# A change to a kernel

A Trainium2 kernel in raw Bass. Each change is traced through the code before it is run; then its result is given, and at the end why.

## The inputs

From the reference program:

~~~python
D_MODEL = 2048
BATCH = 1
SEQ = 256
DEPTH = 1
MIX_WIDTH = D_MODEL
DIFF_WIDTH = MIX_WIDTH // 2
MLA_WIDTH = MIX_WIDTH - DIFF_WIDTH
DIFF_HEAD_DIM = 64
DIFF_V_DIM = 2 * DIFF_HEAD_DIM
DIFF_HEADS = DIFF_WIDTH // DIFF_V_DIM
DIFF_ROT_DIM = DIFF_HEAD_DIM // 4
ROPE_THETA = 500000.0
LAMBDA_INIT_STD = 0.1
MLA_V_DIM = 128
MLA_HEADS = MLA_WIDTH // MLA_V_DIM
MLA_NOPE_DIM = 128
MLA_ROPE_DIM = 64
MLA_ROPE_THETA = 10000.0
Q_LORA_RANK = D_MODEL // 4
KV_LORA_RANK = D_MODEL // 8
D_FF = 4 * D_MODEL
Q_BLOCK = 128
NORM_EPS = 1e-6
N_MOD = 6
DIFF_Q_COLS = DIFF_HEADS * 2 * DIFF_HEAD_DIM
DIFF_K_COLS = DIFF_HEADS * 2 * DIFF_HEAD_DIM
DIFF_V_COLS = DIFF_HEADS * DIFF_V_DIM
IN_COLS = DIFF_Q_COLS + DIFF_K_COLS + DIFF_V_COLS + Q_LORA_RANK + KV_LORA_RANK + MLA_ROPE_DIM
HEAD_DIM = 128
MOBA_HEADS = 8
MOBA_BLOCK = 256
MOBA_TOPK = 3
DSA_HEADS = 8
IDX_HEADS = 16
IDX_DIM = 64
DSA_TOPK_MAX = 256
D_FF_2 = 4 * D_MODEL
ROPE_THETA_2 = 10000.0
Q_CHUNK = 32
RMS_EPS = 1e-6
def setup_inputs(seed=0):
    out = dict(first_inputs(seed))
    for name, value in second_inputs(seed + 1).items():
        if name != "x":
            out[name + "_2"] = value
    return out
def setup_inputs(seed=0):
    import zlib
    import numpy as np
    out = dict(_drawn_inputs(seed))
    spreads = {}
    factors = {'g_norm_mix': 5.476,
     'lambda_q1': 3.966,
     'lambda_k1': 5.527,
     'lambda_q2': 8.0,
     'lambda_k2': 8.0,
     'g_diff_sub': 4.765,
     'g_q_a': 8.0,
     'g_kv_a': 6.742,
     'g_norm_ffn': 2.827,
     'g_pre_mix_2': 2.905,
     'g_post_mix_2': 16.339,
     'g_pre_ffn_2': 49.662,
     'g_post_ffn_2': 89.151}
    for name, (base, spread) in spreads.items():
        noise = np.random.default_rng([zlib.crc32(name.encode()), seed]).standard_normal(out[name].shape)
        drawn = base * np.exp(spread * noise) if base else spread * noise
        out[name] = __import__('jax').numpy.asarray(drawn.astype(out[name].dtype))
    for name, factor in factors.items():
        out[name] = (out[name] * factor).astype(out[name].dtype)
    return out
~~~

## The kernel

This version passes the check below. Parts that the changes do not touch are left out, as marked.

~~~python
from contextlib import ExitStack
import numpy as np
import concourse.bass as bass
from concourse import mybir
ALU = mybir.AluOpType
ACT = mybir.ActivationFunctionType
AX = mybir.AxisListType
F32 = mybir.dt.float32
F32R = mybir.dt.float32r
I32 = mybir.dt.int32
P = 128
D = 2048
S = 256
QT = S // P
KT = D // P
# ... lines 16 to 20 left out
FF = 4 * D
QUARTERS = FF // D
# ... lines 23 to 30 left out
CK = 2
NC = 512
CHUNK = CK * NC
FULL, HALF = KT // CK, KT // CK // 2
# ... lines 35 to 52 left out
    first, chunk, group = {}, 0, 0
    for name, groups, chunks in phases:
        first[name] = (chunk, group)
        chunk, group = chunk + chunks, group + groups
# ... lines 57 to 106 left out
def build(nc, A, out, at):
    first = plan()
# ... lines 109 to 117 left out
    with ctx:
        def sb(name, shape, dt=F32):
            return ctx.enter_context(nc.sbuf_tensor(name, shape, dt))
        def sem(name):
            return ctx.enter_context(nc.semaphore(name))
        xT = sb("xT", [P, KT, S])
        acts = sb("acts", [P, KT, 2 * S], F32R)
# ... lines 125 to 145 left out
        f_acts = sb("f_acts", [P, KT, 2 * S], F32R)
        ps = ctx.enter_context(nc.psum_tensor("ps", [P, 8, 512], F32))
# ... lines 148 to 151 left out
        halves = lambda x: x.rearrange("p (a n) -> p a n", a=2) if len(x.shape) == 2 else x.rearrange("p k (a n) -> p k a n", a=2)
        natural = lambda x: x.rearrange("p (n a) -> p a n", a=2) if len(x.shape) == 2 else x.rearrange("p k (n a) -> p k a n", a=2)
# ... lines 154 to 182 left out
        stat_piece = [sq_sum, cross[:, :, :], sq_piece[0], sq_sum]
# ... lines 184 to 196 left out
        consts_landed, x_landed, out_stored = sem("consts_landed"), sem("x_landed"), sem("out_stored")
        raw_landed = [sem(f"raw_landed{i}") for i in range(RAW)]
        start_landed = [sem(f"start_landed{i}") for i in range(START)]
        ada_landed = [[sem(f"ada_landed{e}{i}") for i in range(ADA)] for e in range(2)]
        gate_landed = [sem(f"gate_landed{i}") for i in range(3)]
        late_landed = [[sem(f"late_landed{e}{i}") for i in range(ADA)] for e in range(2)]
# ... lines 203 to 208 stand in the diff
        SUMMED = {seg: k + 1 for k, seg in enumerate((4, 5, 6, 7, 8, 9, 10, 11))}
        SUM_BANK = {4: 5, 5: 4, 6: 5, 7: 6, 8: 6, 9: 4, 10: 6, 11: 4}
        TURN_BANK = {4: 7, 5: 7, 6: 4, 7: 5, 8: 7, 9: 4, 10: 7, 11: 7}
        SUM_ROWS = {4: proj[:, 8:10, :], 8: proj[:, 48:50, :], 9: work[:, 0, 0:NC], 10: work[:, 0, 0:NC], 11: work[:, 2, 0:NC]}
        SUM_ROWS.update({5 + k: proj[:, 48 + 2 * k:50 + 2 * k, :] for k in range(3)})
        SUM_ROWS = {seg: v if seg in (9, 10, 11) else v.rearrange("p a n -> p (a n)") for seg, v in SUM_ROWS.items()}
        scale_tiles = ([ada_ring[u][:, :] for u in range(2)]
                      + [proj[:, 8 + 4 * k:12 + 4 * k, :].rearrange("p t n -> p (t n)") for k in range(4)])
        scale_landed = [sem(f"scale_landed{i}") for i in range(6)]
        pair_landed = [sem(f"pair_landed{i}") for i in range(PAIRS)]
        vecs_turned, vecs_ready, silu_exp = (sem(n) for n in ("vecs_turned", "vecs_ready", "silu_exp"))
        lam_exp_in, lam_exp, lam_row, lam_spread, lam_ready = (sem(n) for n in ("lam_exp_in", "lam_exp", "lam_row", "lam_spread", "lam_ready"))
        pos_ready, pos_spread, pos_copied, pool_step, angle_ready, sin_ready = (
            sem(n) for n in ("pos_ready", "pos_spread", "pos_copied", "pool_step", "angle_ready", "sin_ready"))
        x_turned, x_ready = sem("x_turned"), sem("x_ready")
        dve_link = sem("dve_link")
        sq_ready, sq_added, sum_spread, normed, n_hi, acts_ready = (
            sem(n) for n in ("sq_ready", "sq_added", "sum_spread", "normed", "n_hi", "acts_ready"))
        mean_ready, root_taken = sem("mean_ready"), sem("root_taken")
        rows_block, turned_block, mods_block = sem("rows_block"), sem("turned_block"), sem("mods_block")
        y_cleared = sem("y_cleared")
        stat_copied = sem("stat_copied")
        stat_ready, stat_read, rs_diagonal, rs_spread = (sem(n) for n in ("stat_ready", "stat_read", "rs_diagonal", "rs_spread"))
        x_updated = sem("x_updated")
        shift_step, shift_roped = sem("shift_step"), sem("shift_roped")
        turned, rope_step, roped, scored, masked, row_max, neg_max, exp_done, inv_sum, second_scaled, probs_ready = (
            sem(n) for n in ("turned", "rope_step", "roped", "scored", "masked", "row_max", "neg_max", "exp_done",
                             "inv_sum", "second_scaled", "probs_ready"))
        p_turned, pT_ready, pv_done, o_stored = (sem(n) for n in ("p_turned", "pT_ready", "pv_done", "o_stored"))
        dn_sq, dn_sum, dn_diagonal, dn_spread, dn_normed, dn_hi = (
            sem(n) for n in ("dn_sq", "dn_sum", "dn_diagonal", "dn_spread", "dn_normed", "dn_hi"))
        o_hi, o_split = sem("o_hi"), sem("o_split")
        wi_turned, wi_copied, ix_scored, ix_relu, ix_summed = (
            sem(n) for n in ("wi_turned", "wi_copied", "ix_scored", "ix_relu", "ix_summed"))
        y_turned, y_copied = sem("y_turned"), sem("y_copied")
# ... lines 244 to 255 left out
        half_landed = [sem(f"half_landed{i}") for i in range(RING)]
        half_used = sem("half_used")
# ... lines 258 to 280 left out
        def reach(t):
            return (t + 1) * P
        def step_out(i):
            return step_banks(i, 0).rearrange("p b (j n) -> p (b j) n", n=S)
        def out_banks(g, tiles=4):
            return ps[:, 2 * (g % 2):2 * (g % 2) + 2, :].rearrange("p b (j n) -> p (b j) n", n=S)[:, 0:tiles, :]
        def wide_banks(g):
            base = "ff1" if g < first["qk2a"][1] else "ff2"
            b = 4 * ((g - first[base][1]) % 2)
            return ps[:, b:b + 4, :]
        OUT1 = [(4 * h + q, q, HALF * h + c) for h in range(2) for q in range(4) for c in range(HALF)]
        out1_first = {g: min(p for p, (h, q, c) in enumerate(OUT1) if h == g) for g, q, c in OUT1}
        out1_last = {g: max(p for p, (h, q, c) in enumerate(OUT1) if h == g) for g, q, c in OUT1}
        out1_done = [max(p for p, (h, r, c) in enumerate(OUT1) if r == q) for q in range(4)]
        BATCHES = QT * IDX_HEADS // 4
        def index_batches(g):
            return {} if not 1 <= g <= BATCHES // 2 else {1: 2 * g - 2, 6: 2 * g - 1}
# ... lines 298 to 304 stand in the diff
            count += {"mix": 3}.get(name, 0)
        def pieces_of(name):
            tiles = norm_tiles[name]
            if name == "mix":
                return [(t, t + 2) for t in range(0, KT, 2)]
            if tiles < KT:
                return [(0, tiles)]
            return [(0, 1), (1, 2), (2, 4), (4, 8), (8, 12), (12, 16)]
        norm_tiles = dict(NORMS)
        split0, count = {}, 0
        for name, tiles in NORMS:
            if name in SPLIT_NORMS:
                split0[name] = count
                count += len(pieces_of(name))
# ... lines 319 to 324 stand in the diff
        def _(sp):
            def load(dst, src):
                sp.dma_start(dst, src).then_inc(consts_landed, 16)
            load(consts[:, :], A["consts"])
            for k, rows in enumerate(VEC_ROWS):
# ... lines 330 to 347 left out
            def chunk(n, d, *parts):
                if n >= RAW:
                    sp.wait_ge(lo_ready, n - RAW + 1 + d)
                for dst, src in parts:
                    sp.dma_start(dst, src).then_inc(raw_landed[n % RAW], 16)
# ... lines 353 to 450 left out
            feed_forward("ff1", tiled["w_ff1"], tiled["w_ff2"])
# ... lines 452 to 465 left out
            feed_forward("ff2", tiled["w_ff1_2"], tiled["w_ff2_2"])
# ... lines 467 to 473 left out
        def _(pool):
# ... lines 475 to 517 left out
            for k, inv in enumerate(("inv_m", "inv_d")):
                link(nc.gpsimd.tensor_scalar(ang[0], pos, const(inv), None, ALU.mult))
                for s, lead in enumerate((0.25, 0.0)):
# ... lines 521 to 524 left out
                    src = ang[0]
                    for c in (c1, c2, c3):
                        link(nc.gpsimd.tensor_scalar(ang[2], ang[1], -c, None, ALU.mult))
                        link(nc.gpsimd.tensor_tensor(a, src, ang[2], ALU.add))
                        src = a
# ... lines 530 to 557 left out
        def _(act):
# ... lines 559 to 566 left out
            def group(n, g, per=FULL, d=0, dg=0, kind="plain", up=0, dup=0, tile=None, batches={}, after={}):
                for c in range(per):
                    split_chunk(n + c + SPLIT, d)
                    if c in after:
                        after[c]()
                    if c in batches:
                        index_relu(batches[c])
                if kind == "up":
                    act.wait_ge(acts_ready, split_done["ffn" if up < 4 * QUARTERS else "preffn"])
                    act.wait_ge(weights_used, n + per + d)
                    act.wait_ge(group_out, g + dg)
                    nc.scalar.activation(halves(cross[:, :, :]), natural(wide_banks(g)[:, :, 0:S]), ACT.Copy).then_inc(first_copied, 1)
                    act.wait_ge(squared, up + 1 + dup)
                    nc.scalar.activation(f_acts[:, tile, 0:S], cross[:, :, :], ACT.Copy).then_inc(ff_hi, 1)
                if kind == "gate":
                    act.wait_ge(weights_used, n + per + d)
                    act.wait_ge(group_out, g)
                    nc.scalar.activation(halves(cross[:, :, :]), natural(out_banks(g)), ACT.Exp, scale=-1.0).then_inc(gate_exp, 1)
# ... lines 585 to 591 left out
            def square(name, q, src):
# ... lines 593 to 595 left out
                dst = sq_piece[q % 2] if q else sq_sum
                nc.scalar.activation(dst[:, 0:b - a, :], src[:, a:b, :], ACT.Square).then_inc(sq_ready, 1)
            def loop(phase, pairs, per=FULL, kind="plain"):
                n0, g0 = first[phase]
                with act.Fori(0, pairs) as i:
                    for u in range(2):
                        group(n0 + u * per, g0 + u, per, i * (2 * per), i * 2, kind=kind)
            def piece_square(name, q, src):
# ... lines 604 to 609 stand in the diff
            def warm_root():
                nc.scalar.activation(work[:, 6, 1000:1002], ones[:, 0:2], ACT.Sqrt)
            def squared_groups(phase, name, src, g1=0, warm=False):
                n0, g0 = first[phase]
                for q in range(4):
                    after = {4: warm_root} if warm and q == 2 else {}
# ... lines 616 to 621 stand in the diff
            def root(dst, mean):
                roots[0] += 1
                act.wait_ge(mean_ready, roots[0])
                nc.scalar.activation(dst, mean, ACT.Sqrt).then_inc(root_taken, 1)
            def norm_root():
                root(rstd, rstd2)
            def norm_split(name, tile0=0, shift=None, tmp=norm_tmp):
                for q, (a, b) in enumerate(pieces_of(name)):
                    act.wait_ge(normed, split0[name] + q + 1)
                    if shift is None:
                        nc.scalar.activation(acts[:, tile0 + a:tile0 + b, 0:S], tmp[:, a:b, :], ACT.Copy).then_inc(n_hi, 1)
# ... lines 633 to 756 left out
            def mla_hi(i):
                act.wait_ge(pv_done, KINDS["mla"][0] + i + 1)
                nc.scalar.activation(acts[:, 8 + 4 * i:12 + 4 * i, 0:S], mla_out(i), ACT.Copy).then_inc(o_hi, 1)
# ... lines 760 to 776 left out
            def heads_hi(i):
                act.wait_ge(weights_used, first["moba"][0] - FULL + 2 * i + 2)
                act.wait_ge(o_stored, 4 + i + 1)
                nc.scalar.activation(acts[:, 4 * i:4 * i + 4, 0:S], proj[:, QUERY[i]:QUERY[i] + 4, :], ACT.Copy).then_inc(o_hi, 1)
            def gated_hi(q):
                n0, g0 = first["dsa"]
                act.wait_ge(weights_used, n0 if q < 2 else n0 + 3 * HALF + 2 * (q - 1))
                act.wait_ge(group_out, g0 + q + 1)
                nc.scalar.activation(acts[:, 4 * q:4 * q + 4, 0:S], proj[:, GATE[q]:GATE[q] + 4, :], ACT.Copy).then_inc(o_hi, 1)
            def output_square(q):
                act.wait_ge(group_out, first["out1"][1] + OUT1[out1_done[q]][0] + 1)
                piece_square("ffn", q, xT)
# ... lines 789 to 792 left out
            hooks.update({out1_done[q] + 1: lambda q=q: output_square(q) for q in range(3)})
            hooks[18] = warm_root
            hooks[27] = lambda: copy_sums(4)
            for p in range(len(OUT1)):
# ... lines 797 to 803 stand in the diff
            norm_split("ffn", shift=3)
            def feed_forward(phase, up0, name, src):
                n0, g0 = first[phase]
                def up_groups(n, g, k, dn, dg, dk):
                    with act.Fori(0, 2) as i:
                        for u in range(2):
                            group(n + FULL * u, g + u, FULL, dn + i * (2 * FULL), dg + i * 2, kind="up", up=k + u, dup=dk + i * 2,
# ... lines 811 to 879 left out
        def _(dve):
# ... lines 881 to 893 left out
            def ada(u, n, place, d=0, dcol=None, pairs=0):
# ... lines 895 to 898 left out
                if s < 8:
                    tile = inner_ring[e][u]
                    dve.wait_ge(ada_landed[e][u], 16 * ((n - 5 * KT) // 2 + 1) + pairs * 16)
# ... lines 902 to 912 left out
                V.scalar_tensor_tensor(part, tile[:, :].unsqueeze(1), col, part, ALU.mult, ALU.add).then_inc(ada_used, 1)
# ... lines 914 to 918 left out
            def finish_row(seg):
                dve.wait_ge(seg_reduced, seg - 1)
                b = VEC["b_ada"] + seg * KT
# ... lines 922 to 928 stand in the diff
                        split_chunk(n + c + SPLIT, d)
                    for h in range(c * ada_steps // per, (c + 1) * ada_steps // per):
                        ada(h % ADA, *adas[h // ADA])
                    if middle is not None and c == MIDDLE + 1:
                        middle()
                    if c in after:
# ... lines 935 to 941 stand in the diff
                if out_first or middle_out:
                    split_chunk(n + per - 1 + SPLIT, d)
            def plain(dst):
                def run(left):
                    V.tensor_copy(halves(dst), natural(left)).then_inc(group_out, 1)
                return run
            def values(dst):
                def run(left):
                    V.tensor_copy(halves(dst), natural(left.rearrange("p (t j) n -> p t (j n)", t=QT))).then_inc(group_out, 1)
                return run
            def residual(tiles, gate):
                def run(left):
# ... lines 954 to 959 stand in the diff
                    dve.wait_ge(first_copied, k + 1 + dk)
                    V.tensor_tensor(halves(cross[:, :, :]), halves(cross[:, :, :]), natural(left[:, :, S:2 * S]), ALU.add).then_inc(ff_summed, 1)
                    dve.wait_ge(ff_summed, k + 1 + dk)
                    V.scalar_tensor_tensor(cross[:, :, :], cross[:, :, :], 0.0, cross[:, :, :], ALU.max, ALU.mult).then_inc(squared, 1)
                    dve.wait_ge(ff_hi, k + 1 + dk)
                    V.tensor_tensor(f_acts[:, tile, S:2 * S], cross[:, :, :], f_acts[:, tile, 0:S].bitcast(F32), ALU.subtract)\
                        .then_inc(group_out, 1)
                return run
            def down_wide(tile, k, dk):
                def run(left):
                    V.tensor_tensor(halves(y[:, tile, :]), halves(y[:, tile, :]), natural(left[:, :, 0:S]), ALU.add).then_inc(down_half, 1)
                    dve.wait_ge(down_half, k + 1 + dk)
                    V.tensor_tensor(halves(y[:, tile, :]), halves(y[:, tile, :]), natural(left[:, :, S:2 * S]), ALU.add).then_inc(group_out, 1)
                return run
            def down(tile):
                def run(left):
                    V.tensor_tensor(halves(y[:, tile, :]), halves(y[:, tile, :]), natural(left), ALU.add).then_inc(group_out, 1)
                return run
            def gates(tile, k):
                def run(left):
                    dve.wait_ge(gate_exp, k + 1)
                    V.tensor_scalar(cross[:, :, :], cross[:, :, :], 1.0, None, ALU.add).then_inc(gate_plus, 1)
                    dve.wait_ge(gate_plus, k + 1)
                    V.reciprocal(proj[:, tile, :], cross[:, :, :]).then_inc(group_out, 1)
                return run
            def times_gate(tile):
                def run(left):
                    V.tensor_tensor(halves(proj[:, tile, :]), halves(proj[:, tile, :]), natural(left), ALU.mult).then_inc(group_out, 1)
                return run
            def add_gated(tile, other, k):
                def run(left):
                    dve.wait_ge(group_out, first["dsa"][1] + k)
                    V.tensor_tensor(halves(cross[:, :, :]), halves(proj[:, other, :]), natural(left), ALU.mult).then_inc(gated, 1)
                    dve.wait_ge(gated, k + 1)
                    V.tensor_tensor(proj[:, tile, :], proj[:, tile, :], cross[:, :, :], ALU.add).then_inc(group_out, 1)
# ... lines 995 to 1048 left out
            mod = lambda seg, t: mods[:, seg * KT + t:seg * KT + t + 1]
# ... lines 1050 to 1327 left out
            def heads_low(i):
                dve.wait_ge(o_hi, 2 + i + 1)
                V.tensor_tensor(acts[:, 4 * i:4 * i + 4, S:2 * S], proj[:, QUERY[i]:QUERY[i] + 4, :],
                                acts[:, 4 * i:4 * i + 4, 0:S].bitcast(F32), ALU.subtract).then_inc(o_split, 1)
            def gated_low(q):
                dve.wait_ge(o_hi, 2 + STEPS + q + 1)
                V.tensor_tensor(acts[:, 4 * q:4 * q + 4, S:2 * S], proj[:, GATE[q]:GATE[q] + 4, :],
                                acts[:, 4 * q:4 * q + 4, 0:S].bitcast(F32), ALU.subtract).then_inc(o_split, 1)
# ... lines 1336 to 1351 left out
            for p, (g, q, c) in enumerate(OUT1):
                if p < len(OUT1) - 1:
                    split_chunk(n0 + p + SPLIT)
                if p in hooks:
# ... lines 1356 to 1362 stand in the diff
            dve.wait_ge(stat_ready, stat_at["ffn"] + 1)
            inverse_root(stat_cols[:, 0:QT], 1.0 / D, tok(0), tok(1), tok(2))
            spread_root(tok(0))
            dve.wait_ge(mod_ready, 3)
            dve.wait_ge(rs_spread, 1)
            norm_split("ffn", xT, ffn_scale[0], lambda t: mod(3, t), ps[:, 5, 0:S])
            def up_groups(n, g, k, dn=0, dg=0, dk=0, adas=lambda i, u: ()):
                with dve.Fori(0, 2) as i:
                    for u in range(2):
                        group(n + FULL * u, g + u, FULL, dn + i * (2 * FULL), dg + i * 2, adas=adas(i, u),
                              out=up(bass.ds(i * 8 + 4 * u, 4), k + u, dk + i * 2), wide=True)
            def down_groups(n, g, k, dn, dg, dk, adas):
                with dve.Fori(0, 2) as i:
                    for u in range(2):
                        group(n + FULL * u, g + u, FULL, dn + i * (2 * FULL), dg + i * 2, adas=adas(i, u),
                              out=down_wide(bass.ds(i * 8 + 4 * u, 4), k + u, dk + i * 2), wide=True)
# ... lines 1379 to 1385 stand in the diff
            n0, g0 = first["ff1"]
            with dve.Fori(0, QUARTERS - 1) as q:
                def tiles(k0):
                    return lambda i, u: [(5 * KT + k0 + 2 * u + e, q * 2, q * KT + i * 4, q * KT + i * 4, q * (KT // 2) + i * 2) for e in range(2)]
                up_groups(n0, g0, 0, q * (8 * FULL), q * 8, q * 4, tiles(0))
                down_groups(n0 + 4 * FULL, g0 + 4, 0, q * (8 * FULL), q * 8, q * 4, tiles(8))
            premix = []
# ... lines 1393 to 1410 left out
            e = QUARTERS - 1
            for u in range(4):
                group(n0 + (8 * e + u) * FULL, g0 + 8 * e + u, out=up(slice(4 * u, 4 * u + 4), 4 * e + u, 0), wide=True,
                      after=gate_halves(u, {} if u else {5: middle_segments}))
            def add_partial(q):
# ... lines 1416 to 1422 stand in the diff
            inverse_root(sums[:, :, 0], 1.0 / D, tok(0), tok(1), tok(2))
            link(V.tensor_tensor(tok(4), tok(0), tok(0), ALU.mult))
# ... lines 1425 to 1431 left out
            dve.wait_ge(acts_ready, split_done["premix"])
            dve.wait_ge(rs_spread, 3)
            def final_update(q):
                def run():
                    for t in range(4 * q, 4 * q + 4):
                        last = V.scalar_tensor_tensor(xT[:, t, :], xT[:, t, :], vec("g_final", t), ps[:, 4, 0:S], ALU.mult, ALU.mult)
                    last.then_inc(x_updated, 1)
# ... lines 1439 to 1441 left out
            def index_sum(b):
# ... lines 1443 to 1445 left out
                for j in range(4):
# ... lines 1447 to 1449 left out
                    V.scalar_tensor_tensor(score, index_relued[b % 2][:, j, 0:reach(t)], wi[:, t, h:h + 1], score,
                                           ALU.mult, ALU.add).then_inc(ix_summed, 1)
            def rotated_groups(phase, phase_v, q0, v0, m0, start=None, batches=lambda g: {}, after={}):
# ... lines 1453 to 1457 left out
                for u in range(2):
                    group(n0 + FULL * u, g0 + u, out=values(vtok(v0)[:, :, u * NC:(u + 1) * NC]), batches=batches(4 + u),
                          adas=[(m0 + 4 + 2 * u + k, 2) for k in range(2)],
# ... lines 1461 to 1506 left out
            for q in range(4):
                group(n0 + q * HALF, g0 + q, HALF, out=add_gated(slice(GATE[q], GATE[q] + 4), slice(GATE[4 + q], GATE[4 + q] + 4), q),
                      adas=[(10 * KT + 4 + q, 4, 0)], after={3: lambda q=q: gated_low(q - 1)} if q else {})
            gated_low(3)
# ... lines 1511 to 1517 stand in the diff
                link(last)
            def post(name, bank):
# ... lines 1520 to 1523 left out
                for q in range(4):
                    tile = slice(4 * q, 4 * q + 4)
                    link(V.tensor_tensor(y[:, tile, :], y[:, tile, :], spread(ps[:, bank, 0:S], 4), ALU.mult))
                    V.tensor_tensor(xT[:, tile, :], xT[:, tile, :], y[:, tile, :], ALU.add).then_inc(x_updated, 1)
            post_cols("g_post_mix_2", 8, 3)
            g0 = first["o2"][1]
            def output_after(q):
                hooks = {4: lambda: scale_piece("post", g0 + q - 1, q - 1, 3)} if q else {}
                if q == 3:
# ... lines 1533 to 1539 stand in the diff
            dve.wait_ge(mod_ready, 9)
            scale = scale_cols(4, "g_pre_ffn_2", 10)
            dve.wait_ge(stat_ready, stat_at["preffn"] + 1)
# ... lines 1543 to 1563 left out
            squared_groups("ff2", "postffn", 8 * e + 4, lambda q: (), lambda q: down(slice(4 * q, 4 * q + 4)), down_after)
# ... lines 1565 to 1567 left out
        def _(pe):
# ... lines 1569 to 1575 left out
            def free(g, dg=0):
                if g >= 2:
                    pe.wait_ge(group_out, g - 1 + dg)
            def product(h, l, right, out, start, stop):
                right_hi, right_lo = moved(right[:, 0:S]), moved(right[:, S:2 * S])
# ... lines 1581 to 1586 stand in the diff
                for c in range(FULL):
                    slot = (n + c) % SPLIT
                    pe.wait_ge(lo_ready, n + c + 1 + d)
                    h = hi[slot][:, :].rearrange("p (t n) -> p t n", n=NC)
                    l = lo[slot][:, :].rearrange("p (t n) -> p t n", n=NC)
                    for t in range(CK):
                        k = CK * c + t
                        if fresh and k in fresh:
                            pe.wait_ge(*fresh[k])
                        both = src[:, k, :].rearrange("p (w a n) -> p w n a", w=2, a=2)
                        for j in range(4):
                            js = slice(j * P, (j + 1) * P)
                            M(out[:, j, :], h[:, t, js], both, start=k == 0, stop=False)
                            last = M(out[:, j, 0:S], l[:, t, js], moved(src[:, k, 0:S]), start=False, stop=k == KT - 1)
                    last.then_inc(weights_used, 1)
# ... lines 1602 to 1608 stand in the diff
                    slot = (n + c) % SPLIT
# ... lines 1610 to 1616 stand in the diff
                        for j, at in enumerate(places):
                            js = slice(j * P, min((j + 1) * P, width))
                            last = product(h[:, t, js], l[:, t, js], src[:, tile0 + k, :], out[0:js.stop - js.start, at, :],
                                           k == 0 and at % 2 == 0, k == CK * per - 1 and (at % 2 == 1 or at + 1 not in places))
                    last.then_inc(weights_used, 1)
                    if middle is not None and c == MIDDLE:
                        middle()
                    if c in batches:
                        index_batch(batches[c])
                    if c in after:
                        after[c]()
                    if pairs and n + c in pair_after:
                        pair(pair_after[n + c])
# ... lines 1630 to 1638 left out
            def value_group(n, g, middle=None, batches={}, pairs=False, after={}):
                free(g)
                for c in range(FULL):
# ... lines 1642 to 1648 left out
                    last.then_inc(weights_used, 1)
# ... lines 1650 to 1685 left out
            def spread_sum(name, bank=4):
                tiles = norm_tiles[name]
# ... lines 1688 to 1691 left out
                tiles = min(tiles, 4)
# ... lines 1693 to 1732 left out
            def start_chunk(n):
# ... lines 1734 to 1739 left out
                for t in range(CK):
                    k = 8 * b + CK * c + t
                    for j in range(4):
                        js = slice(j * P, (j + 1) * P)
# ... lines 1744 to 1877 left out
            for c in range(4):
# ... lines 1879 to 1894 left out
                last.then_inc(weights_used, 1)
                if c == 0:
                    head_spread()
                if c == 1:
                    pe.wait_ge(dn_normed, 1)
# ... lines 1900 to 1907 stand in the diff
            def gather_stats(name):
                width = 2 if name == "final" else 1
                pe.wait_ge(stat_copied, stat_at[name] + 1)
# ... lines 1911 to 1937 left out
            def second_scores():
                mla_values(0)
                pe.wait_ge(group_out, first["out1"][1])
# ... lines 1941 to 1945 left out
            pe.wait_ge(group_out, first["kvb"][1] + 2)
# ... lines 1947 to 1954 left out
            for p, (g, q, c) in enumerate(OUT1):
                if p == out1_first[g]:
# ... lines 1957 to 1959 left out
                pe.wait_ge(lo_ready, n0 + p + 1)
                slot = (n0 + p) % SPLIT
# ... lines 1962 to 1968 stand in the diff
                        last = product(h[:, t, js], l[:, t, js], acts[:, k, :], out[:, j, :], p == out1_first[g] and t == 0 and j % 2 == 0,
                                       p == out1_last[g] and t == CK - 1 and j % 2 == 1)
                last.then_inc(weights_used, 1)
                if p in hooks:
                    hooks[p]()
# ... lines 1974 to 1996 left out
            def step_values(i):
                pe.wait_ge(pT_ready, 2 * (STEP0 + i) + 2)
                pe.wait_ge(group_out, first["gates"][1])
# ... lines 2000 to 2030 left out
            def quarter(n0, g0, dq, fresh=None, last=False):
# ... lines 2032 to 2034 left out
                with pe.Fori(0, 2) as i:
                    for u in range(2):
                        wide_group(n0 + (4 + u) * FULL, g0 + 4 + u, dq * (8 * FULL) + i * (2 * FULL), dq * 8 + i * 2, src=f_acts,
                                   fresh={KT - 4: (group_out, dq * 8 + (g0 + 4))} if u == 0 else None)
            def feed_forward(phase, name, after):
# ... lines 2040 to 2044 left out
                if phase == "ff1":
                    def middle_sums():
                        pe.wait_ge(group_out, g0)
# ... lines 2048 to 2052 left out
                        wide_group(n0 + FULL * u, g0 + u, after={} if u else {2: middle_sums, 4: lambda: turn_sums(5), 5: lambda: turn_sums(6, ready=3), 6: lambda: turn_sums(7, ready=3)})
                else:
                    with pe.Fori(0, 2) as i:
# ... lines 2056 to 2062 stand in the diff
            gather_stats("final")
            idle_products(4)
            spread_root(ps[:, 5, 0:S])
# ... lines 2066 to 2079 left out
            def rotated_groups(phase, phase_v, q0, fresh=None, start=None, batches=lambda g: {}, after={}):
                n0, g0 = first[phase]
                for g in range(4):
                    group(n0 + FULL * g, g0 + g, fresh=fresh if g == 0 else None, batches=batches(g), after=after if g == 0 else {},
                          middle=None if g else start)
                n1, g1 = first[phase_v]
# ... lines 2086 to 2093 left out
            def start_index():
                pe.wait_ge(group_out, first["ki2"][1] + 1)
# ... lines 2096 to 2106 left out
            idle_turns()
            loop("moba", 2, HALF, fresh={0: (o_split, 4), 4: (o_split, 5)})
            loop("dsa", 2, HALF, 8, fresh={0: (o_split, 6), 4: (o_split, 7)})
# ... lines 2110 to 2116 stand in the diff
            idle_products(2, 2)
            spread_root(ps[:, 5, 0:S])
            sum_rows(10, 2)
            for q in range(4):
                idle_products(1, 2)
                piece_stats("preffn", q)
# ... lines 2123 to 2128 left out
            def last_sum():
                pe.wait_ge(group_out, first["ff2"][1] + 8 * QUARTERS - 4)
# ... lines 2131 to 2161 left out
~~~

## The check

Each version is built for the chip and then run in the instruction-level simulator with its race detector on. The run must end, and the outputs must be finite and agree with the reference within bounds. A version can fail by a data race, a semaphore race, a deadlock, NaN or inf, wrong values, a read of memory that it has not written, or a refusal by the build. The simulator fills memory that was never written with NaN and refuses most reads of bytes that still belong to an earlier tile. The race detector takes semaphore waits and drains, with what follows from them, as order. Queue order serves between TensorE's matmuls and transposes, except in the row-tile case below; on another engine it does not order a compute instruction's write after an earlier compute instruction's read, whatever the distance. It also counts as data races, when nothing orders them, two engines on one PSUM bank and 32-partition quadrant, reads included; two matmuls from different row tiles of one tiling mode into one bank and quadrant; and two Pool instructions in which different Q7 cores both read or both write the same 16 partitions, the cores being counted from each operand's start partition. A wait on an engine's compute instruction covers its earlier compute instructions. Most reads of SBUF or PSUM bytes last written under another tensor's name are refused, padding included.

## Change 1, to the kernel above

~~~diff
--- before.py
+++ after.py
@@ -203,6 +203,7 @@
         hi_ready, lo_ready, weights_used = sem("hi_ready"), sem("lo_ready"), sem("weights_used")
         group_out = sem("group_out")
         squared, ff_hi, gate_exp, gate_plus, gated = (sem(n) for n in ("squared", "ff_hi", "gate_exp", "gate_plus", "gated"))
+        tile_done, tile_out, tile_squared = (sem(n) for n in ("tile_done", "tile_out", "tile_squared"))
         first_copied, ff_summed, down_half = (sem(n) for n in ("first_copied", "ff_summed", "down_half"))
         ada_used, acc_cleared, seg_reduced, mod_ready = (sem(n) for n in ("ada_used", "acc_cleared", "seg_reduced", "mod_ready"))
         wide_ready, rows_summed, rows_copied = sem("wide_ready"), sem("rows_summed"), sem("rows_copied")
@@ -298,7 +299,7 @@
         piece0, count = {}, 0
         for name, tiles in NORMS:
             piece0[name] = count
-            count += 0 if name == "premix" else -(-tiles // 4)
+            count += 0 if name == "premix" else 3 if name in ("ffn", "final", "post") else -(-tiles // 4)
         adds0, count = {}, 0
         for name, tiles in NORMS:
             adds0[name] = count
@@ -319,6 +320,7 @@
         split_done = {name: k + len(pieces_of(name)) for name, k in split0.items()}
         stat_at = {name: k for k, name in enumerate(("ffn", "final", "post", "preffn", "postffn"))}
         stat0 = {name: 4 * k for name, k in stat_at.items()}
+        ends_at = {name: k for k, name in enumerate(("ffn", "final", "post"))}
         norm_at = {name: i for i, (name, _) in enumerate(NORMS)}
         block = ctx.enter_context(nc.Block())
         @block.sync
@@ -604,6 +606,11 @@
                 if q == 3:
                     act.wait_ge(stat_read, stat0[name] + 1)
                 nc.scalar.activation(stat_piece[q], src[:, 4 * q:4 * q + 4, :], ACT.Square).then_inc(sq_ready, 1)
+            def tile_squares(name, src, g):
+                act.wait_ge(stat_read, stat0[name] + 1)
+                for j in range(4):
+                    act.wait_ge(tile_out, 3 * ends_at[name] + j + 1) if j < 3 else act.wait_ge(group_out, g + 1)
+                    nc.scalar.activation(stat_piece[3][:, j, :], src[:, 12 + j, :], ACT.Square).then_inc(tile_squared, 1)
             def copy_stats(name):
                 act.wait_ge(stat_read, stat0[name] + 4)
                 nc.scalar.activation(stat_rows, ps[:, 4, 0:S], ACT.Copy).then_inc(stat_copied, 1)
@@ -616,6 +623,9 @@
                     if phase == "ff2" and q == 0:
                         after = {4: lambda: copy_sums(11)}
                     group(n0 + FULL * (g1 + q), g0 + g1 + q, after=after)
+                    if q == 3 and name in ends_at:
+                        tile_squares(name, src, g0 + g1 + q)
+                        continue
                     act.wait_ge(group_out, g0 + g1 + q + 1)
                     piece_square(name, q, src)
             roots = [0]
@@ -797,7 +807,7 @@
                 split_chunk(first["out1"][0] + p + SPLIT)
                 if p in hooks:
                     hooks[p]()
-            output_square(3)
+            tile_squares("ffn", xT, first["out1"][1] + OUT1[out1_done[3]][0])
             copy_stats("ffn")
             root(tok(0), tok(1))
             act.wait_ge(mod_ready, 3)
@@ -922,7 +932,7 @@
                 V.tensor_tensor(mods[:, seg * KT:(seg + 1) * KT].rearrange("p (j c) -> p j c", c=4),
                                 ps[:, TURN_BANK.get(seg, 7), :].rearrange("p (c j n) -> p n j c", c=4, j=4)[:, 0],
                                 vecs[:, b:b + KT].rearrange("p (j c) -> p j c", c=4), ALU.add).then_inc(mod_ready, 1)
-            def group(n, g, per=FULL, d=0, dg=0, tiles=4, adas=(), out=None, middle=None, batches={}, after={}, out_first=False, middle_out=None, wide=False):
+            def group(n, g, per=FULL, d=0, dg=0, tiles=4, adas=(), out=None, middle=None, batches={}, after={}, out_first=False, middle_out=None, wide=False, by_tile=False):
                 ada_steps = ADA * len(adas)
                 for c in range(per):
                     if not (c == per - 1 and (out_first or middle_out)):
@@ -935,7 +945,8 @@
                         after[c]()
                     if c - 1 in batches:
                         index_sum(batches[c - 1])
-                dve.wait_ge(weights_used, n + per + d)
+                if not by_tile:
+                    dve.wait_ge(weights_used, n + per + d)
                 out(wide_banks(g) if wide else out_banks(g, tiles))
                 if middle_out:
                     middle_out()
@@ -954,6 +965,22 @@
                     for j, tile in enumerate(tiles):
                         last = V.scalar_tensor_tensor(halves(xT[:, tile, :]), natural(left[:, j, :]), mod(gate, tile), halves(xT[:, tile, :]), ALU.mult, ALU.add)
                     last.then_inc(group_out, 1)
+                return run
+            def tile_ready(name, j, n):
+                dve.wait_ge(tile_done, 3 * ends_at[name] + j + 1) if j < 3 else dve.wait_ge(weights_used, n)
+            def residual_by_tile(name, gate, n):
+                def run(left):
+                    for j in range(4):
+                        x = halves(xT[:, 12 + j, :])
+                        tile_ready(name, j, n)
+                        V.scalar_tensor_tensor(x, natural(left[:, j, :]), mod(gate, 12 + j), x, ALU.mult, ALU.add)\
+                            .then_inc(tile_out if j < 3 else group_out, 1)
+                return run
+            def plain_by_tile(name, dst, n):
+                def run(left):
+                    for j in range(4):
+                        tile_ready(name, j, n)
+                        V.tensor_copy(halves(dst[:, j, :]), natural(left[:, j, :])).then_inc(tile_out if j < 3 else group_out, 1)
                 return run
             def up(tile, k, dk):
                 def run(left):
@@ -1356,7 +1383,9 @@
                     hooks[p]()
                 if p + 6 < 2 * KT:
                     scale_ada(p + 6)
-                if p == out1_last[g]:
+                if p == len(OUT1) - 1:
+                    residual_by_tile("ffn", 2, n0 + p + 1)(out_banks(g0 + g))
+                elif p == out1_last[g]:
                     dve.wait_ge(weights_used, n0 + p + 1)
                     residual(range(4 * q, 4 * q + 4), 2)(out_banks(g0 + g))
             split_chunk(n0 + len(OUT1) - 1 + SPLIT)
@@ -1379,7 +1408,8 @@
             def squared_groups(phase, name, g1, adas, out, after=lambda q: {}):
                 n0, g0 = first[phase]
                 for q in range(4):
-                    group(n0 + FULL * (g1 + q), g0 + g1 + q, adas=adas(q), out=out(q), after=after(q), out_first=q == 3)
+                    group(n0 + FULL * (g1 + q), g0 + g1 + q, adas=adas(q), out=out(q), after=after(q), out_first=q == 3,
+                          by_tile=q == 3 and name in ends_at)
             dve.wait_ge(acts_ready, split_done["ffn"])
             dve.wait_ge(acc_cleared, 3)
             dve.wait_ge(y_cleared, 1)
@@ -1416,7 +1446,7 @@
                 for t in range(4 * q, 4 * q + 4):
                     last = V.scalar_tensor_tensor(xT[:, t, :], y[:, t, :], mod(5, t), xT[:, t, :], ALU.mult, ALU.add)
                 link(last)
-            squared_groups("ff1", "final", 8 * e + 4, lambda q: (), lambda q: residual(range(4 * q, 4 * q + 4), 5),
+            squared_groups("ff1", "final", 8 * e + 4, lambda q: (), lambda q: residual(range(4 * q, 4 * q + 4), 5) if q < 3 else residual_by_tile("final", 5, n0 + 8 * FULL * QUARTERS),
                            lambda q: gate_halves(4 + q, {5: lambda: add_partial(q)}))
             dve.wait_ge(stat_ready, stat_at["final"] + 1)
             sums = stat_cols.rearrange("p (t a) -> p t a", a=2)
@@ -1511,7 +1541,10 @@
             def post_cols(g, seg, k):
                 link(V.tensor_tensor(cols[:, k, :], mods[:, seg * KT:(seg + 1) * KT], vecs[:, VEC[g]:VEC[g] + KT], ALU.mult))
             def scale_piece(name, g, q, k):
-                dve.wait_ge(sq_ready, piece0[name] + q + 1)
+                if q == 3 and name in ends_at:
+                    dve.wait_ge(tile_squared, 4 * ends_at[name] + 4)
+                else:
+                    dve.wait_ge(sq_ready, piece0[name] + q + 1)
                 dve.wait_ge(group_out, g + 1)
                 for t in range(4 * q, 4 * q + 4):
                     last = V.tensor_scalar(y[:, t, :], y[:, t, :], cols[:, k, t:t + 1], None, ALU.mult)
@@ -1533,7 +1566,7 @@
                     hooks.update({1: lambda: ada(0, 11 * KT - 1, 4), 3: lambda: ada(1, 11 * KT - 1, 4)})
                 return hooks
             squared_groups("o2", "post", 0, lambda q: [(10 * KT + 8 + (0, 3, 5)[q] + k, 4, 0) for k in range((3, 2, 2)[q])] if q < 3 else (),
-                           lambda q: plain(y[:, 4 * q:4 * q + 4, :]), output_after)
+                           lambda q: plain(y[:, 4 * q:4 * q + 4, :]) if q < 3 else plain_by_tile("post", y[:, 12:16, :], first["ff2"][0]), output_after)
             scale_piece("post", g0 + 3, 3, 3)
             post("post", 5)
             finish_row(10)
@@ -1581,6 +1614,13 @@
                 M(out, h, right_hi, start=start, stop=False)
                 M(out, h, right_lo, start=False, stop=False)
                 return M(out, l, right_hi, start=False, stop=stop)
+            def last_products(h, l, right, j, out):
+                for t in range(CK):
+                    js = slice(j * P, (j + 1) * P)
+                    last = product(h[:, t, js], l[:, t, js], right(t), out[:, j, :], False, t == CK - 1 and j % 2 == 1)
+                if j < 3:
+                    last.then_inc(tile_done, 1)
+                return last
             def wide_group(n, g, d=0, dg=0, src=acts, fresh=None, after={}):
                 free(g, dg)
                 out = wide_banks(g)
@@ -1602,7 +1642,7 @@
                     if c in after:
                         after[c]()
             def group(n, g, per=FULL, d=0, dg=0, src=acts, tile0=0, width=NC, places=(0, 1, 2, 3), fresh=None, middle=None, batches={},
-                      pairs=False, after={}):
+                      pairs=False, after={}, by_tile=False):
                 free(g, dg)
                 out = out_banks(g)
                 for c in range(per):
@@ -1610,7 +1650,10 @@
                     pe.wait_ge(lo_ready, n + c + 1 + d)
                     h = hi[slot][:, 0:CK * width].rearrange("p (t n) -> p t n", n=width)
                     l = lo[slot][:, 0:CK * width].rearrange("p (t n) -> p t n", n=width)
-                    for t in range(CK):
+                    if by_tile and c == per - 1:
+                        for j in range(4):
+                            last = last_products(h, l, lambda t: src[:, tile0 + CK * c + t, :], j, out)
+                    for t in range(0 if by_tile and c == per - 1 else CK):
                         k = CK * c + t
                         if fresh and k in fresh:
                             pe.wait_ge(*fresh[k])
@@ -1900,8 +1943,12 @@
                     turn("turn64", proj[:, QR:QR + 4, :], g0 - 1)
             MLA0 = 2 * KINDS["mla"][0]
             def piece_stats(name, q):
-                pe.wait_ge(sq_ready, piece0[name] + q + 1)
+                by_tile = q == 3 and name in ends_at
+                if not by_tile:
+                    pe.wait_ge(sq_ready, piece0[name] + q + 1)
                 for j in range(4):
+                    if by_tile:
+                        pe.wait_ge(tile_squared, 4 * ends_at[name] + j + 1)
                     left = pair_wide[:, 4 * q + j, :] if name == "final" else ones[:, 0:32]
                     last = M(ps[32 * j:32 * j + 32, 4, 0:S], left, stat_piece[q][:, j, :], start=q == 0, stop=q == 3)
                 last.then_inc(stat_read, 1)
@@ -1962,7 +2009,10 @@
                 h = hi[slot][:, :].rearrange("p (t n) -> p t n", n=NC)
                 l = lo[slot][:, :].rearrange("p (t n) -> p t n", n=NC)
                 out = out_banks(g0 + g)
-                for t in range(CK):
+                if p == len(OUT1) - 1:
+                    for j in range(4):
+                        last = last_products(h, l, lambda t: acts[:, CK * c + t, :], j, out)
+                for t in range(0 if p == len(OUT1) - 1 else CK):
                     k = CK * c + t
                     for j in range(4):
                         js = slice(j * P, (j + 1) * P)
@@ -2056,7 +2106,8 @@
                         for u in range(2):
                             wide_group(n0 + FULL * u, g0 + u, i * (2 * FULL), i * 2)
                 for q in range(4):
-                    group(n0 + (4 + q) * FULL, g0 + 4 + q, src=f_acts, fresh={KT - 4: (group_out, g0 + 4)} if q == 0 else None, after=after(q))
+                    group(n0 + (4 + q) * FULL, g0 + 4 + q, src=f_acts, fresh={KT - 4: (group_out, g0 + 4)} if q == 0 else None, after=after(q),
+                          by_tile=q == 3 and phase == "ff1")
             feed_forward("ff1", "ffn", lambda q: {4: lambda: piece_stats("final", q - 1)} if q else {})
             idle_products(5)
             piece_stats("final", 3)
@@ -2110,7 +2161,7 @@
             n0, g0 = first["o2"]
             for q in range(4):
                 group(n0 + FULL * q, g0 + q, fresh={4 * b: (o_split, 8 + b) for b in range(4)} if q == 0 else None,
-                      after={4: lambda: piece_stats("post", q - 1)} if q else {})
+                      after={4: lambda: piece_stats("post", q - 1)} if q else {}, by_tile=q == 3)
             idle_products(3, 2)
             piece_stats("post", 3)
             gather_stats("post")
~~~

### Trace

1. The diff, hunk by hunk.
- Three new semaphores: `tile_done`, `tile_out`, `tile_squared`.
- `piece0`: "ffn", "final" and "post" now count 3 `sq_ready` increments each.
- `ends_at` = {ffn: 0, final: 1, post: 2}.
- ScalarE `tile_squares`: four Squares of `src[:, 12 + j, :]` into `stat_piece[3][:, j, :]`, which is `sq_sum`.
- ScalarE `squared_groups`: q == 3 of "final" and "post" calls `tile_squares`.
- ScalarE out1 tail: `output_square(3)` becomes `tile_squares("ffn", ...)`.
- VectorE `group`: a `by_tile` flag drops `dve.wait_ge(weights_used, n + per + d)`.
- VectorE `tile_ready`, `residual_by_tile`, `plain_by_tile`: reads of `left[:, j, :]` in PSUM, one tile at a time.
- VectorE out1 loop: the last p uses `residual_by_tile("ffn", 2, n0 + p + 1)`.
- VectorE `squared_groups` passes `by_tile`; "final" uses `residual_by_tile`.
- `scale_piece` waits on `tile_squared` for q == 3.
- "post" uses `plain_by_tile` into `y[:, 12:16, :]`.
- TensorE `last_products`: the last chunk runs with j outer and t inner, and increments `tile_done` for j < 3.
- TensorE `group` takes `by_tile`; `piece_stats` waits on `tile_squared` per j.
- TensorE out1, ff1 and o2 last groups use the tile order.

2. Constants: KT = 16, CK = 2, FULL = 8, HALF = 4, S = 256. OUT1 has 2 × 4 × 4 = 32 entries. At p = 31, h = 1, q = 3, c index 3, so the entry is (g = 7, q = 3, c = 7). `out1_done[3]` = 31 and `OUT1[31][0]` = 7. The tiles are 4q..4q+3 = 12..15, which matches `12 + j`.

3. `tile_done` counts. TensorE adds 3 per name (j = 0, 1, 2), in the order ffn, final, post: 1..3, 4..6, 7..9. VectorE waits `3 * ends_at[name] + j + 1`, which gives 1, 2, 3; 4, 5, 6; 7, 8, 9. Only TensorE increments it, attached to a matmul. Each wait has one producer.

4. `tile_out` and `group_out`. VectorE increments `tile_out` for j < 3 and `group_out` once at j = 3, so the group count is unchanged. ScalarE waits 1..3, 4..6, 7..9, then `group_out >= g + 1` with g = out1 group + 7, the value the old `output_square(3)` used. The numbers meet.

5. `tile_squared`. ScalarE adds 4 per name. TensorE waits `4 * ends_at + j + 1`: 1..4, 5..8, 9..12. `scale_piece("post", ..., 3, 3)` waits 4 × 2 + 4 = 12 before overwriting `y[:, 12:16]`, so the Square reads of y are done. "postffn" is not in `ends_at` and keeps `sq_ready`.

6. `sq_ready`. `piece_square` now runs for q = 0, 1, 2 on the three names, 3 increments each, and `piece0` counts 3. NORMS is left out; if those names hold 16 tiles the old count was 4, and dropping one call each leaves 3.

7. `weights_used` for j = 3. For ffn it is `n0 + p + 1`, the old value. For final it is `n0 + 8 * FULL * QUARTERS` = n0 + 256. With e = 3, g1 = 28 and q = 3, the old wait was n0 + 8 × 31 + 8 = n0 + 256, the same. For post it is `first["ff2"][0]`, against n0 + 32 of "o2"; the phases list is left out, so whether ff2 follows o2 directly cannot be read here.

8. Write after read on `stat_piece[3]`. It is the same tensor as `stat_piece[0]`. `act.wait_ge(stat_read, stat0[name] + 1)` stands first in `tile_squares` and covers TensorE's q = 0 read of it. That line orders the overwrite.

9. Accumulation flags. `last_products` passes start False in the last chunk only. The starts remain at k == 0 or at `p == out1_first[g]` (p = 28 for g = 7). The reorder of t and j changes no set or clear of the written-bits, since no start lies inside the chunk. Sums per tile keep the same t order.

10. Bank geometry. `out_banks(g)` takes `ps[:, 2 * (g % 2):2 * (g % 2) + 2, :]` and rearranges `"p b (j n) -> p (b j) n"` with n = 256. A bank holds 512 fp32, so j = 0 is columns 0..255 and j = 1 columns 256..511 of the first bank; j = 2 and j = 3 share the second bank. The `j % 2 == 0` start and `j % 2 == 1` stop in the passing code agree with this pairing. Each `out[:, j, :]` spans all 128 partitions, hence all four quadrants.

11. Does anything keep VectorE off a bank that TensorE still writes? Run p = 31 on TensorE. j = 0: 2 × 3 = 6 matmuls into the first bank, the last incrementing `tile_done` to 1. j = 1: 6 matmuls into the same bank, columns 256..511, with no wait in `last_products` or `product` before them; `tile_done` reaches 2 at their end. On VectorE, `residual_by_tile` j = 0 waits `tile_done >= 1`, then reads `natural(left[:, 0, :])` from the first bank. The old `dve.wait_ge(weights_used, n0 + p + 1)` before the whole group is gone from this branch; it now stands only before j = 3.

12. Could an earlier VectorE wait cover the j = 1 matmuls? At p = 31 `split_chunk` is skipped by `if p < len(OUT1) - 1`, and `scale_ada(p + 6)` is skipped as 37 ≥ 32. The hooks dictionary is left out. A hook there covering the chunk would have to wait on an increment after the j = 1 matmuls, and the printed increments of that kind are `tile_done` 2 and 3 and `weights_used`; the printed j = 0 wait asks for `tile_done` 1 only. In the other direction TensorE never waits on `tile_out`. So the VectorE read of tile 0 and the TensorE writes of tile 1 are unordered on one bank and quadrant. The Trainium skill, PSUM — Partial Sum Buffer, states that two engines on one bank and quadrant collide even at disjoint columns, and that guarding must go by bank, not by address. The check counts this pair as a data race.

13. The other tiles. The j = 1 read waits `tile_done >= 2`, while TensorE writes the second bank: ordered. The j = 2 read waits `tile_done >= 3` while the j = 3 matmuls write the same second bank: the same conflict again. The j = 3 read waits `weights_used`: ordered.

14. "final" and "post" repeat it. VectorE's `group` skips the `weights_used` wait under `by_tile`, and `out_first=q == 3` postpones the last `split_chunk` until after `out(...)`. `residual_by_tile` and `plain_by_tile` read tiles 0 and 2 while tiles 1 and 3 are written.

15. Operands. Each new VectorE op has one PSUM input; the view is `natural(left[:, j, :])` on two dims, which both lambdas handle. ScalarE Squares read SBUF tiles written by VectorE under `tile_out`. No space grows beyond three semaphores.

16. Weighing. The build should succeed, and the semaphore counts balance, so no hang is expected, with the post value of step 7 resting on left-out lines. The bank conflict of steps 11 and 12 lacks an ordering wait on every schedule and is met first, at the out1 tail for "ffn", j = 0 against j = 1. The forecast is a data race of the PSUM bank kind.

Verdict before the run: it fails with a data race (chance of passing: 4 in 100).

### Result

The version failed with a data race.

~~~text
PsumBankConflict: PSUM bank conflict (core 0): DVE READ(ps) and the earlier PE WRITE(ps) both use PSUM bank 2, partitions 0-31, and nothing orders them: the earlier instruction is PE instruction #2827 and engine DVE is only synchronized with PE instructions through #2821.
Prior Instruction I-11743 :  PE Matmult out=[dt.float32@ps_set+1280:[[4096, 128], [1, 256]]] in=[dt.float32r@acts_set+7680:[[8192, 128], [1, 128], [128, 2]], dt.float32r@lo3_set+640:[[1024, 128], [1, 128]]] start_tensor_calc=False stop_tensor_calc=True tile_size=(128, 128) tile_position=(0, 0)  update:S[tile_done]++1
Current Instruction I-5859 : DVE TensorScalarPtr wait:S[tile_done]>=1 out=[dt.float32@xT_set+3072:[[4096, 128], [1, 256]]] in=[dt.float32@ps_set+1024:[[4096, 128], [1, 2], [2, 128]], dt.float32@mods_set+44:[[192, 128], [1, 1]], dt.float32@xT_set+3072:[[4096, 128], [1, 256]]] op0=AluOpType.mult reverse0=False op1=AluOpType.add reverse1=False apply_transpose=False is_tensor_scalar_addr=False is_scalar_tensor_tensor=True is_tensor_tensor_scan=False negate_second_output=False  update:S[tile_out]++1
~~~

## Trying a fix

Steps 11 and 12 found this fault. The DVE read starts at `ps` offset 1024 and waits `tile_done` for 1; PE #2827 writes offset 1280, tile 1 of bank 2, while DVE is synchronized through #2821 only. Step 13 names tile 2's twin. `tile_ready` must wait per bank.

~~~diff
--- before.py
+++ after.py
@@ -968,5 +968,5 @@
                 return run
             def tile_ready(name, j, n):
-                dve.wait_ge(tile_done, 3 * ends_at[name] + j + 1) if j < 3 else dve.wait_ge(weights_used, n)
+                dve.wait_ge(tile_done, 3 * ends_at[name] + 2) if j < 2 else dve.wait_ge(weights_used, n)
             def residual_by_tile(name, gate, n):
                 def run(left):
~~~

Tiles 0 and 1 now wait for the last matmul into the first bank, tiles 2 and 3 for the last one into the second, in all three phases. The third `tile_done` increment comes later on the same engine than the two counted, so no semaphore race follows. No wait leads back from TensorE to `tile_out`, so no cycle appears. What remains is the post target `first["ff2"][0]` and left-out users of `sq_ready` counts, which the first fault may have hidden. Chance of passing: 85 in 100.

The patched version passed the check.

The pass confirms the wait per bank, and with it steps 6 and 7's open counts for this check; no chip ran it. The patch cures the fault. It gives up the overlap of tile 0's read with tile 1's matmuls, and of tile 2's with tile 3's. "No wait leads back from TensorE" holds only directly: `piece_stats` waits on `tile_squared`, which follows `tile_out`, but after the last matmuls of the group, so no cycle forms.

## Why change 1 failed

The rule is in the message and in the Trainium skill, PSUM — Partial Sum Buffer: two engines that use one bank and quadrant at the same time collide, even at disjoint columns. That page reports an error status and mostly wrong reads on trn2 when they overlap, so the fault is real on a chip whenever the read overlaps those writes. In the passing kernel `dve.wait_ge(weights_used, n0 + p + 1)` held the read until the whole chunk was done.

The trace in hindsight. Steps 10 to 12 decided it: the bank pairing, the 2 × 3 = 6 unguarded matmuls of j = 1 (#2822 to #2827), and the lost `weights_used` wait. The message settles step 12's doubt: no left-out hook orders VectorE past #2821. Step 6 rested on the left-out NORMS and step 7 on the left-out phases list; the patched version keeps the 3 in `piece0` and `first["ff2"][0]`, and passes. The further conflicts of steps 13 and 14 were not reported by any run; the patched version orders those reads too, since all go through `tile_ready`.

To carry over. When a wait on a whole matmul group is replaced by per-tile waits before a PSUM read, compute the bank of every tile and check that no later, still unwaited matmul writes the bank and quadrant being read. Two 256-column fp32 tiles in one bank and quadrant conflict when two different engines use them and nothing orders the two uses, even though their columns are disjoint.
